# A change to a kernel

A Trainium2 kernel in Tile. Each change is traced through the code before it is run; then its result is given, and at the end why.

## The inputs

From the reference program:

~~~python
D_MODEL = 2048
BATCH = 1
SEQ = 256
DEPTH = 1
HEAD_DIM = 128
NSA_HEADS = 8
NSA_KV_HEADS = 2
CMP_LEN = 32
CMP_STRIDE = 16
CMP_HIDDEN = 2 * HEAD_DIM
SEL_BLOCK = 64
SEL_TOP_N = 16
NSA_WINDOW = 512
NSA_Q_CHUNK = 64
SWA_HEADS = 8
SWA_KV_HEADS = 2
SWA_WINDOW = 128
MOBA_HEADS = 8
MOBA_KV_HEADS = 2
MOBA_BLOCK = 256
MOBA_TOP_K = 3
MOBA_Q_CHUNK = 16
BAND_BLOCK = 128
N_BUCKETS = 32
BUCKET_MAX_DIST = 128
TOTAL_HEADS = NSA_HEADS + SWA_HEADS + MOBA_HEADS
N_BRANCHES = 3
MIX_WIDTH = NSA_HEADS * HEAD_DIM
D_FF = 4 * D_MODEL
RMS_EPS = 1e-6
NEG_INF = -1e30
FORCE_SCORE = 1e30
TINY = 1e-30
SPLIT_POINTS = tuple(int(v) for v in np.cumsum(SPLIT_SIZES)[:-1])
D_IN = sum(SPLIT_SIZES)
DEPTH_2 = 2
CHUNK = 64
Q_BLOCK = 128
NORM_EPS = 1e-6
A_HEADS = 8
A_HEAD_DIM = 128
IDX_HEADS = 16
IDX_DIM = 64
TOPK_MAX = 256
POOL_WINDOWS = (2, 4, 8, 16)
POOL_GROUP = 256
POOL_WIDTH = POOL_GROUP * len(POOL_WINDOWS)
C_HEADS = 8
Q_LORA = 512
KV_LORA = 256
QK_NOPE = 128
QK_ROPE = 64
def setup_inputs(seed=0):
    out = dict(first_inputs(seed))
    for name, value in second_inputs(seed + 1).items():
        if name != "x":
            out[name + "_2"] = value
    return out
def setup_inputs(seed=0):
    import zlib
    import numpy as np
    out = dict(_drawn_inputs(seed))
    spreads = {}
    factors = {'swa_sinks': 4.01,
     'norm_mix': 3.519,
     'q_norm_g_2': 8.0,
     'kv_norm_g_2': 4.335,
     'lru_ba_2': 200.0,
     'lru_bx_2': 153.408,
     'lru_conv_b_2': 64.0,
     'lru_wa_2': 35.768,
     'lru_lambda_2': 26.432,
     'lru_conv_w_2': 8.0,
     'lru_wx_2': 8.0}
    for name, (base, spread) in spreads.items():
        noise = np.random.default_rng([zlib.crc32(name.encode()), seed]).standard_normal(out[name].shape)
        drawn = base * np.exp(spread * noise) if base else spread * noise
        out[name] = jnp.asarray(drawn.astype(out[name].dtype))
    for name, factor in factors.items():
        out[name] = (out[name] * factor).astype(out[name].dtype)
    return out
~~~

## The kernel

This version passes the check below. Parts that the changes do not touch are left out, as marked.

~~~python
# ... lines 1 to 5 stand in the diff
import concourse.tile as tile
from concourse import mybir
from concourse.bass_utils import run_bass_kernel_spmd
F32 = mybir.dt.float32
F32R = mybir.dt.float32r
BF16 = mybir.dt.bfloat16
I32 = mybir.dt.int32
AF = mybir.ActivationFunctionType
ALU = mybir.AluOpType
AX = mybir.AxisListType
P = 128
T = 256
DM = 2048
KT = DM // P
# ... lines 20 to 28 stand in the diff
    groups = []
    fs = list(fs)
    ks = ks or list(range(k0, k0 + nk))
    if nk >= 16:
        while head and len(fs) >= 4:
            four, fs = fs[:4], fs[4:]
            flat = [(k, f) for k in ks for f in four]
            groups.append((four, [flat[i:i + 16] for i in range(0, len(flat), 16)]))
            head = False
        for f in fs:
            flat = [(k, f) for k in ks]
            groups.append(([f], [flat[i:i + 16] for i in range(0, len(flat), 16)]))
    else:
        per = 16 // nk
        for i in range(0, len(fs), per):
# ... lines 44 to 48 left out
            groups.append((some, [flat]))
    return groups
def pack_w(w, groups):
# ... lines 52 to 54 left out
    for _, chunks in groups:
        for ch in chunks:
            ks = np.array([k for k, _ in ch])
            fs = np.array([f for _, f in ch])
            outs.append(t[ks, :, fs, :].transpose(1, 0, 2).reshape(P, len(ch) * P))
# ... lines 60 to 113 left out
GA = chunk_specs(16, [8, 9, 10, 11, 12, 13, 16, 17] + list(range(0, 8)))
# ... lines 115 to 127 left out
GCD = chunk_specs(16, list(range(7, 15)) + list(range(7)) + list(range(15, 23)))
GQU = chunk_specs(4, range(12))
GKU = chunk_specs(2, range(8))
def host_arrays(i):
# ... lines 132 to 154 left out
    cw1 = np.asarray(i["cmp_w1"])[0].reshape(2, 4, 8, P, 256)
# ... lines 156 to 177 left out
    a["wCD"] = pack_w(cols, GCD)
# ... lines 179 to 188 left out
    v = {"norm_mix": i["norm_mix"][0], "norm_mlp": i["norm_mlp"][0], "norm_final": i["norm_final"],
# ... lines 190 to 204 left out
class Kern:
    def __init__(self, ctx, tc, I, out, dbg=None, stop=None):
        self.tc, self.nc, self.I, self.out = tc, tc.nc, I, out
        self.dbg_out = dbg or {}
        self.stop = stop
        tp = lambda name, **k: ctx.enter_context(tc.tile_pool(name=name, **k))
        self.cp = tp("cp", bufs=1)
        self.wp = tp("wp", bufs=2)
        self.ap = tp("ap", bufs=NACT)
        self.ep = tp("ep", bufs=2)
        self.sp = tp("sp", bufs=4)
        self.dp = tp("dp", bufs=1, space=bass.MemoryType.DRAM)
# ... lines 217 to 223 stand in the diff
    def act_tile(self, dt=F32, name="a"):
        return self.ap.tile([P, 512], dt, tag="act", name=name, bufs=NACT)
    def tmp(self, w=T, tag="u", bufs=4, dt=F32):
        return self.ep.tile([P, w], dt, tag=tag, name=tag, bufs=bufs)
    def small(self, w, tag, bufs=3):
        return self.sp.tile([P, w], F32, tag=tag, name=tag, bufs=bufs)
# ... lines 230 to 232 left out
        return self.pp.tile([P, 512], F32, tag="ps", name="ps_s", bufs=2)
# ... lines 234 to 236 left out
        return self.pp.tile([P, 512], F32, tag="po", name="ps_o", bufs=1)
    def vec(self, name, f):
        o, w = VEC[name]
        return self.vecs[:, o + f:o + f + 1]
# ... lines 241 to 260 stand in the diff
            self.nc.sync.dma_start(q[i], ap[:, i * 512:(i + 1) * 512])
        return q
    def raw_chunk(self, ap, w=2048):
# ... lines 264 to 284 stand in the diff
        fs, chunks = group
# ... lines 286 to 299 stand in the diff
                first, last = seen[f] == 0, seen[f] == tot[f] - 1
                mm = nc.tensor.matmul
                if f in direct:
                    mm(ps[f][:, 0:T], lhsT=h, rhs=x[:, 0:T], start=first, stop=False)
                    mm(ps[f][:, 0:T], lhsT=h, rhs=x[:, T:2 * T], start=False, stop=False)
                    mm(ps[f][:, 0:T], lhsT=l, rhs=x[:, 0:T], start=False, stop=last)
                elif first:
                    mm(ps[f], lhsT=h, rhs=x, start=True, stop=False)
                    mm(ps[f][:, T:2 * T], lhsT=l, rhs=x[:, 0:T], start=False, stop=last)
                else:
                    mm(ps[f][:, T:2 * T], lhsT=l, rhs=x[:, 0:T], start=False, stop=False)
                    mm(ps[f], lhsT=h, rhs=x, start=False, stop=last)
                seen[f] += 1
        out = []
        for f in fs:
            e = evac(f, ps[f])
            if e is not None and next(e, e) is not e:
                out.append(e)
# ... lines 318 to 321 left out
    def linear(self, groups, w, a, evac, k0=0, norm=None, rate=0.0, c=0, direct=()):
        rest = []
        for i, g in enumerate(groups):
            n = len(g[1])
            early = norm is not None and i < 2
            some = self.group(g, [w[c + j] for j in range(n)], a, evac, k0, norm.pre if early and i == 0 else None,
                              direct, early)
            c += n
            if early:
                rest += some
                if i == 0:
                    norm.stats()
                if i == min(1, len(groups) - 1):
                    norm.finish()
                    for e in rest:
# ... lines 337 to 342 stand in the diff
            self.credit -= 1.0
            while self.side:
                try:
                    next(self.side[0])
# ... lines 347 to 349 left out
    def drain_to(self, left):
        while len(self.side) > left:
            for _ in self.side.pop(0):
                pass
    def drain(self):
        while self.side:
            for _ in self.side[0]:
# ... lines 357 to 359 left out
    def sum_ps(self, ps, out=None):
        t0 = self.tmp(tag="t0", bufs=3)
        self.nc.scalar.copy(t0, ps[:, T:2 * T])
        u = self.tmp(tag="u", bufs=4) if out is None else out
        self.tt(u, ps[:, 0:T], t0, ADD)
        return u
    def linear_tok(self, w, nk, cols, ngrp, a, evac, rate=0.0):
# ... lines 367 to 370 left out
        for g in range(ngrp):
            ps = {(th, s): self.acc_ps() for th in range(2) for s in range(sub)}
            for c in range(nk // per):
                wh, wl = self.chunk(w[ci])
                ci += 1
                for kk in range(per):
                    k = c * per + kk
                    st, sp = k == 0, k == nk - 1
                    for th in range(2):
                        h = a[k][:, th * P:(th + 1) * P]
                        l = a[k][:, T + th * P:T + (th + 1) * P]
                        for s in range(sub):
                            o = kk * cols + s * 512
                            nc.tensor.matmul(ps[th, s], lhsT=h, rhs=wh[:, o:o + 512], start=st, stop=False)
                            nc.tensor.matmul(ps[th, s], lhsT=h, rhs=wl[:, o:o + 512], start=False, stop=False)
                            nc.tensor.matmul(ps[th, s], lhsT=l, rhs=wh[:, o:o + 512], start=False, stop=sp)
                if c < nk // per - 1:
                    self.step(rate)
            for (th, s), p in ps.items():
                evac(th, g * sub + s, p)
            self.step(rate)
    def narrow(self, w_ap, n, a, sel):
        nc = self.nc
        raw = self.raw_chunk(w_ap, KT * n)
        ps = self.s_ps()
        for i in range(2):
            wt = self.act_tile(F32R, "wnar")
            r3 = raw[:, i * 8 * n:(i + 1) * 8 * n].rearrange("p (k n) -> p k n", n=n)
            w3 = wt[:, :16 * n].rearrange("p (k n) -> p k n", n=2 * n)
            nc.scalar.copy(w3[:, :, 0:n], r3)
            self.tt(w3[:, :, n:2 * n], r3, w3[:, :, 0:n].bitcast(F32), SUB)
# ... lines 402 to 407 left out
        for th in range(2):
            for part in range(2):
                o = part * T + th * P
                nc.tensor.matmul(po[:, th * n:(th + 1) * n], lhsT=z[0:2 * n, o:o + P],
                                 rhs=self.cst[0:2 * n, sel:sel + n], start=(part == 0), stop=(part == 1))
        return po
    def stat(self, st, src, scale=None):
        sq = self.tmp(tag="sq", bufs=3)
        if scale is None:
            self.nc.scalar.activation(sq, src, AF.Square)
        else:
            self.nc.scalar.activation(sq, src, AF.Square, scale=scale)
        if st[1] is not None:
            if st[0] is None:
                st[0] = self.ep.tile([P, T], F32, tag="nacc", name="nacc", bufs=2)
                self.nc.gpsimd.tensor_copy(st[0], st[1])
            else:
                self.tt(st[0], st[0], st[1], ADD, self.nc.gpsimd)
        st[1] = sq
# ... lines 427 to 445 stand in the diff
        return r
    def over_partitions(self, r, warm=0):
# ... lines 448 to 454 stand in the diff
        if warm:
# ... lines 456 to 468 stand in the diff
            pass
# ... lines 470 to 493 stand in the diff
        return n
    def softmax(self, qk, row, add, sink=None, gate=None, guard=True):
        nc = self.nc
        ps = self.s_ps()
        n = len(qk)
        for i, (q, k) in enumerate(qk):
            nc.tensor.matmul(ps[:, 0:T], lhsT=q[:, P:T], rhs=k, start=(i == 0), stop=(i == n - 1))
        for i, (q, k) in enumerate(qk):
            nc.tensor.matmul(ps[:, T:T + P], lhsT=q[:, 0:P], rhs=k[:, 0:P], start=(i == 0), stop=(i == n - 1))
        lg = self.tmp(384, "lg", 2)
        mx, den = self.small(2, "mx"), self.small(2, "den")
        add1, add0 = add
        self.stt(lg[:, 0:T], ps[:, 0:T], row[:, 1:2], add1, MUL, ADD)
        self.stt(lg[:, T:T + P], ps[:, T:T + P], row[:, 0:1], add0, MUL, ADD)
        nc.vector.tensor_reduce(out=mx[:, 1:2], in_=lg[:, 0:T], axis=AX.X, op=MAX, negate=True)
        nc.vector.tensor_reduce(out=mx[:, 0:1], in_=lg[:, T:T + P], axis=AX.X, op=MAX, negate=True)
        if sink is not None:
            self.ts(mx, mx, sink[1], None, MIN)
# ... lines 512 to 514 left out
        if sink is not None:
            es = self.small(2, "es")
            nc.scalar.activation(es, mx, AF.Exp, bias=sink[0])
            self.tt(den, den, es, ADD)
        if guard:
            self.ts(den, den, TINY, None, MAX)
        rd = self.small(2, "rd")
        nc.vector.reciprocal(rd, den)
        if gate is not None:
            self.tt(rd, rd, gate, MUL)
        self.ts(p[:, 0:T], p[:, 0:T], rd[:, 1:2], None, MUL)
        self.ts(p[:, T:T + P], p[:, T:T + P], rd[:, 0:1], None, MUL)
        return p
    def after(self, ins):
        return self.tc.issue_after(ins.ins)
    def softmax_blocks(self, qk, row, bm, box):
        nc = self.nc
        ps = self.s_ps()
        for i, (q, k) in enumerate(qk):
            nc.tensor.matmul(ps[:, 0:T], lhsT=q[:, P:T], rhs=k, start=(i == 0), stop=False)
        nc.tensor.matmul(ps[:, P:T], lhsT=bm[:, 0:P], rhs=bm[:, P:T], start=False, stop=True)
        for i, (q, k) in enumerate(qk):
            nc.tensor.matmul(ps[:, T:T + P], lhsT=q[:, 0:P], rhs=k[:, 0:P], start=(i == 0), stop=False)
        nc.tensor.matmul(ps[:, T:T + P], lhsT=bm[:, 0:P], rhs=bm[:, P:T], start=False, stop=True)
        mx, den, rd = self.small(2, "mx"), self.small(2, "den"), self.small(2, "rd")
        p = self.tmp(384, "p", 2)
        for th, a, e in ((1, 0, T), (0, T, T + P)):
            nc.vector.tensor_reduce(out=mx[:, th:th + 1], in_=ps[:, a:e], axis=AX.X, op=MAX, negate=True)
        self.tt(mx, mx, row, MUL)
        for th, a, e in ((1, 0, T), (0, T, T + P)):
            with self.after(box["last"]):
                box["exp"] = nc.scalar.activation(p[:, a:e], ps[:, a:e], AF.Exp, bias=mx[:, th:th + 1],
                                                  scale=row[:, th:th + 1], accum_out=den[:, th:th + 1])
        nc.vector.reciprocal(rd, den)
        for th, a, e in ((1, 0, T), (0, T, T + P)):
            self.ts(p[:, a:e], p[:, a:e], rd[:, th:th + 1], None, MUL)
        return p
    def transposed(self, p):
        nc = self.nc
        pt = self.t_ps()
        for o, s in ((0, T), (P, 0), (2 * P, P)):
            nc.tensor.transpose(pt[:, o:o + P], p[:, s:s + P], self.ident)
        pts = self.tmp(384, "pts", 2)
        nc.scalar.copy(pts, pt[:, 0:384])
# ... lines 559 to 563 left out
    def heads(self, units):
        units = list(units)
        p, pts = {}, {}
        for i in range(len(units) + 2):
# ... lines 568 to 573 left out
            yield
    def out_split(self, po, dname=None):
        a = self.act_tile(F32R, "o")
        self.nc.scalar.copy(a[:, 0:T], po[:, 0:T])
        self.tt(a[:, T:2 * T], po[:, 0:T], a[:, 0:T].bitcast(F32), SUB)
        return a
    def load_x(self, pairs=range(8)):
        if pairs[0] == 0:
            self.x, self.x2 = [], []
        for i in pairs:
            t = self.act_tile(name="x")
            self.nc.sync.dma_start(t, self.I["xT"][i])
            self.x2.append(t)
            self.x += [t[:, 0:T], t[:, T:2 * T]]
    def setup(self):
        nc, I = self.nc, self.I
        self.ones = self.cp.tile([P, P], F32, tag="ones", name="ones")
        nc.gpsimd.memset(self.ones, 1.0)
# ... lines 592 to 600 stand in the diff
        nc, I = self.nc, self.I
        nc.sync.dma_start(self.cst, I["cst"])
        nc.sync.dma_start(self.vecs[:, 16:NVEC], I["vecs"][:, 16:NVEC])
    def bias_tables(self):
        nc, I = self.nc, self.I
# ... lines 606 to 620 left out
    def repeat_bias(self, h):
        with self.tc.issue_after(self.loaded.ins):
            self.nc.sync.dma_start(self.rep[h // 8][h % 8], self.gd[h:h + 1, :].to_broadcast([P, 512]))
    def toeplitz(self, h, t=None):
        if t is None:
# ... lines 626 to 632 left out
    def put(self, store, i, ps, rb=None, name="z"):
# ... lines 634 to 636 left out
        if rb is None:
            self.sum_ps(ps, d)
        else:
            u = self.sum_ps(ps)
            yield
            self.tt(d, u, rb.rb, MUL)
        return d
    def tok_evac(self, store, r, name):
        def ev(th, g, ps):
            store[th, g] = self.act_tile(name=name)
            self.nc.scalar.activation(store[th, g], ps, AF.Copy, scale=r[:, th:th + 1])
        return ev
    def compress(self, kc, vc):
        nc, I, half = self.nc, self.I, self.half
# ... lines 651 to 656 left out
        for kv, src in ((0, kc), (1, vc)):
            blk = [self.act_tile(F32R, "blk")[:, :480].rearrange("p (l m) -> p l m", l=8) for _ in range(4)]
            for n in range(2):
                s = src[:, n * T:(n + 1) * T]
                win = bass.AP(tensor=s.tensor, offset=s.offset, ap=[s.ap[0], [1, 32], [16, 15]])
                pe = cpos[:, kv * 32:(kv + 1) * 32].unsqueeze(2).to_broadcast([P, 32, 15])
                bt = self.act_tile(name="bt")
                b3 = bt[:, :480].rearrange("p (l c) -> p l c", l=32)
                self.tt(b3, win, pe, ADD)
                for i, b in enumerate(blk):
                    hi, src3 = b[:, :, n * 15:(n + 1) * 15], b3[:, i * 8:(i + 1) * 8, :]
                    nc.scalar.copy(hi, src3)
# ... lines 669 to 681 stand in the diff
                    low = (hp[0:30, 0:256], blk[c][:, l8, 0:30], wl[:, w])
                    for i, (o, lhs, rhs) in enumerate((big, low) if l == 0 else (low, big)):
                        nc.tensor.matmul(o, lhsT=lhs, rhs=rhs, start=(l == 0 and i == 0), stop=(l == 31 and i == 1))
                yield
            hs = self.act_tile(name="hsum")
            nc.vector.tensor_copy(hs[0:60, 0:256], hp[0:60, 0:256])
            h2 = self.s_ps()
            for jh in range(2):
                nc.tensor.matmul(h2[:, jh * 30:(jh + 1) * 30], lhsT=hs[0:60, jh * P:(jh + 1) * P],
                                 rhs=self.cst[0:60, C_S30:C_S30 + 30], start=True, stop=True)
            hid = self.cp.tile([P, 2, 30], F32, tag=f"hid{kv}", name=f"hid{kv}")
            nc.scalar.activation(hid.rearrange("p j m -> p (j m)"), h2[:, 0:60], AF.Gelu_apprx_tanh)
            ps = self.s_ps()
            if kv == 0:
# ... lines 696 to 712 left out
            yield
    def scores_cmp(self, qa, rs, gs, toe, box):
# ... lines 715 to 718 left out
        for th in range(2):
# ... lines 720 to 729 left out
            for i in range(4):
                bias = toe[i].rearrange("p (h s) -> p h s", h=2)[:, :, s0:T:16]
                self.stt(l3[:, 2 * i:2 * i + 2, 0:nk], p3[:, 2 * i:2 * i + 2, 0:nk], rs[:, th:th + 1], bias, MUL, ADD)
            mx = self.small(8, "mxc", 1)
            nc.vector.tensor_reduce(out=mx, in_=l3, axis=AX.X, op=MAX)
            self.tt(l3, l3, mx.unsqueeze(2).to_broadcast([P, 8, 15]), SUB)
# ... lines 736 to 741 left out
            den = self.small(8, "denc", 1)
            nc.vector.tensor_reduce(out=den, in_=e3, axis=AX.X, op=ADD)
            self.ts(den, den, TINY, None, MAX)
            rd = self.small(8, "rdc", 1)
# ... lines 746 to 748 left out
        yield
        pct = box["pct"] = self.act_tile(name="pct")
        pt = self.t_ps()
        for g in range(2):
            for th in range(2):
                nc.tensor.transpose(pt[:, g * T + th * P:g * T + (th + 1) * P],
                                    pc[:, th * T + g * P:th * T + (g + 1) * P], self.ident)
        nc.scalar.copy(pct, pt)
# ... lines 757 to 774 stand in the diff
        self.bias_tables()
        toe = {}
        def bias_a():
            for h in range(8):
                self.repeat_bias(h)
                if h % 2:
                    yield
# ... lines 782 to 785 left out
            yield
        self.side = [self.compress(kv[0], kv[1]), bias_a()]
        self.linear(GA[2:], I["wA"], hs, a_evac, c=c, rate=0.6)
        va = {}
        self.linear_tok(I["wAv"], KT, 512, 1, hs, self.tok_evac(va, r, "va"), rate=0.6)
        ga = self.narrow(I["wAg"], 24, hs, C_S24)
        gs = self.cp.tile([P, 2, 24], F32, tag="gs", name="gs")
        for th in range(2):
            nc.scalar.activation(gs[:, th, :], ga[:, th * 24:(th + 1) * 24], AF.Sigmoid, scale=r[:, th:th + 1])
        oa, ob, oc = [], [], []
        box = {}
        def unit_a(h, m):
            g, b = h // 4, 32 * (h % 4)
            kk, tb = (kv[2] if m == 1 else kv[4]), half(toe, h)
            def first():
                return self.softmax([(half(qa, h), kk[:, g * T:(g + 1) * T])], rs, (tb, tb[:, P:T]),
                                    gate=gs[:, :, h * 3 + m])
            def second(pts):
                if m == 1:
                    box["po"] = self.o_ps()
                    nc.tensor.matmul(box["po"][:, 0:T], lhsT=self.vcr[b:b + 32, g, :],
                                     rhs=box["pct"][b:b + 32, g * T:(g + 1) * T], start=True, stop=False)
                po, vo = box["po"], (m - 1) * 256 + g * P
                self.pv(po, va[0, 0][:, vo:vo + P], va[1, 0][:, vo:vo + P], pts, False, m == 2)
                if m == 2:
                    oa.append(self.out_split(po))
# ... lines 812 to 814 left out
            return first, second
        def heads_a():
            yield from self.scores_cmp(qa, rs, gs, toe, box)
            yield from self.heads(unit_a(h, m) for h in range(8) for m in (1, 2))
        qb, kb, qc, kc, vbc = {}, {}, {}, {}, {}
        def plain(q, k):
            def ev(f, ps):
# ... lines 822 to 824 left out
            return ev
        self.side.append(heads_a())
        self.linear(GB, I["wB"], hs, plain(qb, kb), rate=1.0)
# ... lines 828 to 834 left out
        def units_bc(o, q, k, vo, h0, sinks):
            def unit(h):
                g = h // 4
                def first():
# ... lines 839 to 851 left out
        for m, o in enumerate((oa, ob, oc)):
# ... lines 853 to 855 left out
            self.linear(GG[m * 16:(m + 1) * 16], I["wG"], hs,
                        lambda f, ps: self.put(gt, f - m * 16, ps, n, name="gt"), c=m * 16, rate=0.625)
# ... lines 858 to 860 left out
            def y_evac(f, ps):
# ... lines 862 to 867 left out
                if m == 1:
                    self.tt(a, a, y, ADD)
                else:
                    self.tt(y, a, y, ADD)
                    s16[f] = self.act_tile(F32R, "s16")
                    self.split(s16[f], y)
            self.linear(GY, I["wY"][m], o, y_evac)
            if m == 0:
                acc = gt
            if m == 1:
                self.load_x()
        def res_evac(f, ps):
            self.tt(self.x[f], self.x[f], self.sum_ps(ps), ADD)
        self.linear(GSQ, I["wO"], s16, res_evac)
        self.dump("x1")
        n = self.normed("norm_mlp")
        for hf in range(2):
            hid = []
            def up_evac(f, ps):
                u = self.sum_ps(ps)
                yield
                self.tt(u, u, n.rb, MUL)
                self.stt(u, u, 0.0, u, MAX, MUL)
                a = self.act_tile(F32R, "hid")
                self.split(a, u)
                hid.append(a)
            self.linear(GUP[hf], I[f"wU{hf}"], n.hs, up_evac, norm=n if hf == 0 else None)
            self.linear(GDN[hf], I[f"wD{hf}"], hid, res_evac, k0=32 * hf)
        self.dump("x2")
    def normed_twice(self, g1, g2):
# ... lines 898 to 901 left out
        n.hs, st, st2 = [], [None, None], [None, None]
        gg = self.small(KT, "gg", 1)
        a, b = VEC[g1][0], VEC[g2][0]
        self.tt(gg, self.vecs[:, a:a + KT], self.vecs[:, b:b + KT], MUL)
        def pre(f):
            t = k.act_tile(F32R, "hs")
            k.split(t, k.x[f], gg[:, f:f + 1])
            n.hs.append(t)
# ... lines 910 to 917 stand in the diff
            n.rb1 = k.over_partitions(r1)[1]
        def rest():
            for f in range(KT):
                k.nc.scalar.activation(k.x[f], k.x[f], AF.Copy, scale=k.vec(g1, f))
                k.tt(k.x[f], k.x[f], n.rb1, MUL, k.nc.gpsimd)
                if f % 2:
                    yield
        n.pre, n.finish, n.rest, n.stats = pre, finish, rest, lambda: None
# ... lines 926 to 932 stand in the diff
            else:
                if f % 2 == 0:
# ... lines 935 to 945 stand in the diff
            self.tt(ts[f], self.half(m, f), pb, MUL)
        nc.scalar.copy(rb, pb)
        def add(f, last=False):
            if f in ts:
                self.tt(self.x[f], self.x[f], ts[f], ADD)
                return
            t, d = self.tmp(), self.half(m, f)
            if last:
                e = nc.gpsimd if f % 3 == 2 else None
                self.tt(t, d, rb, MUL, e)
                self.tt(self.x[f], self.x[f], t, ADD, e)
            else:
                self.tt(t, d, rb, MUL, nc.gpsimd if f % 3 == 2 else None)
                self.tt(self.x[f], self.x[f], t, ADD, nc.gpsimd)
        return add
    def ffn(self, l, before):
        nc, I = self.nc, self.I
        n = self.normed(f"ffn_pre{l}", before)
        hid, gate = [], {}
        def ev(f, ps):
            u = self.sum_ps(ps)
            yield
            self.tt(u, u, n.rb, MUL)
            c = self.tmp(tag="cv", bufs=4)
            nc.scalar.activation(c, u, AF.Identity, bias=self.vec(f"cb{l}", f), scale=self.vec(f"cw{l}2", f))
            self.stt(c[:, 1:T], u[:, 0:T - 1], self.vec(f"cw{l}1", f), c[:, 1:T], MUL, ADD)
            self.stt(c[:, 2:T], u[:, 0:T - 2], self.vec(f"cw{l}0", f), c[:, 2:T], MUL, ADD)
# ... lines 973 to 975 left out
            else:
                self.tt(c, c, gate[f - 32], MUL)
                a = self.act_tile(F32R, "hid")
                self.split(a, c)
                hid.append(a)
        self.linear(GF_UP, I[f"wFU{l}"], n.hs, ev, norm=n)
        return self.out_linear(GF_DN, I[f"wFD{l}"], hid, f"ffn_post{l}")
    def mixer_ab(self):
        nc, I, half = self.nc, self.I, self.half
        n = self.normed_twice("norm_final", "mix_pre0")
        hs = n.hs
        qi, q, k, u8, ki = {}, {}, {}, {}, {}
        def ev(f, ps):
# ... lines 989 to 1003 left out
        for th in range(2):
            self.ts(wi[:, th], wp[:, th * 16:(th + 1) * 16], r[:, th:th + 1], (64 ** -0.5) * (16 ** -0.5), MUL, MUL)
        msk = self.act_tile(name="msk")[:, 0:384]
        def select():
# ... lines 1008 to 1024 left out
            for a, e in ((T, T + P), (0, T)):
                for it in range(8):
                    t8 = self.small(8, "t8")
# ... lines 1028 to 1037 left out
        def unit(h):
            def first():
# ... lines 1040 to 1081 left out
        last = None
        for i, g in enumerate(POOL_ORDER):
# ... lines 1084 to 1088 left out
            last = this
# ... lines 1090 to 1096 left out
    def rotary(self):
        nc = self.nc
        pi = self.act_tile(I32, "posi")[:, 0:T]
        nc.sync.dma_start(pi, self.I["pos"].to_broadcast([P, T]))
        rp = self.act_tile(name="rp")
        ang, kk = rp[:, 0:T], rp[:, T:2 * T]
        nc.vector.tensor_copy(ang, pi)
        self.ts(ang, ang, self.cst[:, C_FR:C_FR + 1], None, MUL)
        magic = 12582912.0
        self.ts(kk, ang, 1.0 / (2 * math.pi), magic, MUL, ADD)
        self.ts(kk, kk, magic, None, SUB)
        rest = 2 * math.pi
        for part in range(4):
            if part < 3:
                e = math.floor(math.log2(abs(rest)))
                cpart = math.floor(rest * 2.0 ** (7 - e)) * 2.0 ** (e - 7)
            else:
                cpart = float(np.float32(rest))
            rest -= cpart
            self.stt(ang, kk, -cpart, ang, MUL, ADD)
        fpi = float(np.nextafter(np.float32(math.pi), np.float32(0)))
        self.ts(ang, ang, fpi, -fpi, MIN, MAX)
        cssn = self.act_tile(name="cssn")
        cs, sn = cssn[:, 0:T], cssn[:, T:2 * T]
        nc.scalar.activation(sn, ang, AF.Sin, scale=self.cst[:, C_SG:C_SG + 1])
        self.stt(kk, ang, -1.0, ang, MUL, MAX)
        self.ts(kk, kk, -1.0, math.pi / 2, MUL, ADD)
        last = nc.scalar.activation(cs, kk, AF.Sin)
        swap = self.act_tile(name="swap")[:, 0:P]
        for i in range(4):
            nc.gpsimd.tensor_copy(swap[:, i * 32:(i + 1) * 32], self.ident[:, (i ^ 1) * 32:(i ^ 1) * 32 + 32])
        def rope(x, o):
            ps = self.s_ps()
            nc.tensor.matmul(ps[:, 0:T], lhsT=swap, rhs=x, start=True, stop=True)
            t = self.tmp()
            self.tt(t, ps[:, 0:T], sn, MUL)
            self.tt(o, x, cs, MUL)
            return self.tt(o, o, t, ADD)
        return rope, last
    def lru_decay(self):
        nc = self.nc
        lo, lw = VEC["lam"]
        lam = self.vecs[:, lo:lo + lw]
        ab = self.small(8, "lab", 1)
        self.stt(ab, lam, -1.0, lam, MUL, MAX)
        ex = self.small(8, "lex", 1)
        nc.scalar.activation(ex, ab, AF.Exp, scale=-1.0)
        z = self.small(8, "lz", 1)
        self.ts(z, ex, 2.0, None, ADD)
        nc.vector.reciprocal(z, z)
        self.tt(z, z, ex, MUL)
        z2 = self.small(8, "lz2", 1)
        self.tt(z2, z, z, MUL)
        s8 = self.cp.tile([P, 8], F32, tag="s8", name="s8")
        self.ts(s8, z2, 1.0 / 17, 1.0 / 15, MUL, ADD)
        for n in (13, 11, 9, 7, 5, 3, 1):
            self.tt(s8, s8, z2, MUL)
            self.ts(s8, s8, 1.0 / n, None, ADD)
        self.tt(s8, s8, z, MUL)
        self.ts(ab, lam, -1.0, 0.0, MUL, MAX)
        self.stt(s8, s8, 2.0, ab, MUL, ADD)
        self.ts(s8, s8, -8.0, None, MUL)
# ... lines 1159 to 1164 stand in the diff
        stq, stk = [None, None], [None, None]
        def conv(i):
            if i % 2 == 0:
                xc[i // 2] = self.act_tile(name="xc")
            x, o = half(xl, i), half(xc, i)
# ... lines 1170 to 1176 stand in the diff
                    self.tt(o[:, d:T], o[:, d:T], u[:, d:T], ADD, nc.gpsimd)
                else:
                    self.stt(o[:, d:T], x[:, 0:T - d], self.vec(f"lcw{t}", i), o[:, d:T], MUL, ADD)
        def ev(f, ps):
            if f < 4:
                self.stat(stq, (yield from self.put(cq, f, ps, n, name="cq")))
            elif f < 6:
                self.stat(stk, (yield from self.put(ckv, f - 4, ps, n, name="ckv")))
            elif f < 7:
                yield from self.put(kx, 0, ps, n, name="kx")
            elif f < 15:
                yield from self.put(xl, f - 7, ps, n, name="xl")
                conv(f - 7)
            else:
# ... lines 1191 to 1197 stand in the diff
                rqk[key] = self.norm_of(st, n_ * P)
                for f in range(n_):
                    a = self.act_tile(F32R, "hqk")
                    self.split(a, half(src, f), self.vec(gname, f))
                    dst.append(a)
                yield
            box["rope"](half(kx, 0), kr)
        c = self.linear(GCD[:5], I["wCD"], hs, ev, norm=n)
# ... lines 1206 to 1214 stand in the diff
                ps = self.s_ps()
                for j in range(2):
                    nc.tensor.matmul(ps[:, j * T:(j + 1) * T], lhsT=lw[j * 2 + i // 4][:, i % 4 * P:(i % 4 + 1) * P],
                                     rhs=half(xc, i), start=True, stop=True)
                with self.after(last):
                    nc.scalar.activation(half(gr, i), ps[:, 0:T], AF.Sigmoid, bias=self.vec("lba", i))
                    sg = nc.scalar.activation(half(gi, i), ps[:, T:2 * T], AF.Sigmoid, bias=self.vec("lbx", i))
                self.tt(half(gi, i), half(gi, i), half(xc, i), MUL, nc.gpsimd)
                if i % 2:
                    yield
            for i in range(8):
# ... lines 1226 to 1228 left out
                with self.after(sg):
                    nc.scalar.activation(a, th, AF.Exp, scale=s8[:, i:i + 1])
                    tn = nc.scalar.activation(th, th, AF.Tanh, scale=s8[:, i:i + 1])
                a2 = self.tmp()
                nc.scalar.activation(a2, a, AF.Square)
                self.stt(th, a2, 1.0, th, ADD, MUL)
                if i % 2:
                    yield
            for i in range(8):
                sq, th = self.tmp(tag="cv", bufs=4), half(gr, i)
                self.ts(sq, th, -1.0, 2.0 ** -116, MUL, MAX)
                with self.after(tn):
                    box["last"] = nc.scalar.activation(sq, sq, AF.Sqrt)
                self.stt(th, th, -(2.0 ** -116), sq, ALU.is_le, MUL)
                self.tt(half(gi, i), half(gi, i), th, MUL, nc.gpsimd)
# ... lines 1244 to 1253 stand in the diff
        self.linear(GKU, I["wKU"], hk, lambda f, ps: self.put(kn, f, ps, rqk["k"], name="kn"))
        self.linear_tok(I["wKV"], 2, 1024, 1, hk, self.tok_evac(v, rqk["k"].r, "v"))
        qr = {}
        for i in range(4):
            if i % 2 == 0:
                qr[i // 2] = self.act_tile(name="qr")
            rope_end = box["rope"](half(qn, 8 + i), half(qr, i))
        rs = self.cp.tile([P, 2], F32, tag="rs", name="rs3")
        self.ts(rs, rqk["q"].r, 192 ** -0.5, None, MUL)
        bm = self.act_tile(BF16, "bm")
        nc.gpsimd.tensor_copy(bm[:, 0:P], self.ident)
        nc.gpsimd.tensor_copy(bm[:, P:2 * P], self.cst[:, C_CM + T:C_CM + T + P])
        o16 = []
        def unit(h):
            b = 64 * (h % 2)
            def first():
                qk = [(half(qn, h), half(kn, h)), (half(qr, h // 2)[b:b + 64, :], kr[b:b + 64, :])]
                return self.softmax_blocks(qk, rs, bm, box)
            def second(pts):
# ... lines 1273 to 1275 left out
                o16.append(self.out_split(po))
                with self.after(rope_end):
                    nc.vector.tensor_tensor_scan(out=half(gr, h), data0=half(at, h), data1=half(gi, h), initial=0.0,
                                                 op0=MUL, op1=ADD)
            return first, second
        def gelu(i, before):
            y = half(yg, i)
            with self.after(before):
                return nc.scalar.activation(y, y, AF.Gelu_apprx_tanh)
# ... lines 1285 to 1291 stand in the diff
            if i > 1:
                gelu(i, box["exp"])
            y = half(yg, i)
            self.tt(y, half(gr, i), y, MUL)
            a = self.act_tile(F32R, "dl")
            self.split(a, y)
            o16.append(a)
# ... lines 1299 to 1305 left out
    def run(self):
        self.setup()
        self.block1()
        add = self.mixer_ab()
        add = self.ffn(0, add)
        self.dump("x5")
        add = self.mixer_cd(add)
        self.dump("x6")
        add = self.ffn(1, add)
        for f in range(KT):
            add(f, True)
            if f % 2:
                self.nc.sync.dma_start(self.out[f // 2], self.x2[f // 2])
def build(nc, arrays, dbg=None, stop=None):
    I = {n: nc.dram_tensor(n, a.shape, mybir.dt.from_np(a.dtype), kind="ExternalInput").ap() for n, a in arrays.items()}
    out = nc.dram_tensor("outT", (8, P, 512), F32, kind="ExternalOutput").ap()
    D = {n: nc.dram_tensor(n, s, F32, kind="ExternalOutput").ap() for n, s in (dbg or {}).items()}
    with tile.TileContext(nc, schedule_with_timeline_sim=True) as tc, ExitStack() as ctx:
        Kern(ctx, tc, I, out, D, stop).run()
def kernel(**inputs):
# ... lines 1326 to 1330 left out
    return np.ascontiguousarray(o.transpose(3, 0, 2, 1).reshape(1, T, DM))
~~~

## The check

Each version is built for the chip and then run in the instruction-level simulator with its race detector on. The run must end, and the outputs must be finite and agree with the reference within bounds. A version can fail by a data race, a semaphore race, a deadlock, NaN or inf, wrong values, a read of memory that it has not written, or a refusal by the build. The simulator fills memory that was never written with NaN and refuses most reads of bytes that still belong to an earlier tile. Tile gives a tile its slot at its first write; tiles of one tag take their slots in the order in which the code first writes them, while other ready work may be reordered; a deadlock over slots is found when the kernel is built.

## Change 1, to the kernel above

~~~diff
--- before.py
+++ after.py
@@ -1,5 +1,5 @@
 import math
-from contextlib import ExitStack
+from contextlib import ExitStack, nullcontext
 import numpy as np
 import concourse.bacc as bacc
 import concourse.bass as bass
@@ -20,9 +20,8 @@
 NEG = -1e30
 TINY = 1e-30
 NACT = 56
-POOL_TAPS = 2
-YG, YR, YH, RR = 14, 1.0, 2.0, 1.7
-WARM = (24, 3, 5)
+ORDERED = {mybir.EngineType.Activation, mybir.EngineType.DVE}
+WARM = (14, 3, 5)
 EPS = 1e-6
 ADD, SUB, MUL, MAX, MIN = ALU.add, ALU.subtract, ALU.mult, ALU.max, ALU.min
 def chunk_specs(nk, fs, k0=0, head=True, ks=None):
@@ -217,7 +216,8 @@
         ps = bass.MemoryType.PSUM
         self.pp = tp("pp", bufs=1, space=ps)
         self.side, self.credit = [], 0.0
-        self.first = True
+        self.chain, self.splits = [], []
+        self.first = 2
     def dbg(self, name, ap):
         if name in self.dbg_out:
             self.nc.sync.dma_start(self.dbg_out[name], ap)
@@ -241,20 +241,23 @@
     def tt(self, out, a, b, op, eng=None):
         return (eng or self.nc.vector).tensor_tensor(out=out, in0=a, in1=b, op=op)
     def stt(self, out, a, s, b, op0, op1):
-        self.nc.vector.scalar_tensor_tensor(out=out, in0=a, scalar=s, in1=b, op0=op0, op1=op1)
+        return self.nc.vector.scalar_tensor_tensor(out=out, in0=a, scalar=s, in1=b, op0=op0, op1=op1)
     def ts(self, out, a, s1, s2, op0, op1=None):
         if op1 is None:
             return self.nc.vector.tensor_scalar(out=out, in0=a, scalar1=s1, scalar2=None, op0=op0)
         else:
             self.nc.vector.tensor_scalar(out=out, in0=a, scalar1=s1, scalar2=s2, op0=op0, op1=op1)
-    def split(self, a, src, g=None):
+    def split(self, a, src, g=None, quick=False):
         nc = self.nc
         if g is None:
             nc.scalar.copy(a[:, 0:T], src)
             self.tt(a[:, T:2 * T], src, a[:, 0:T].bitcast(F32), SUB)
         else:
-            nc.scalar.activation(a[:, 0:T], src, AF.Copy, scale=g)
-            self.stt(a[:, T:2 * T], src, g, a[:, 0:T].bitcast(F32), MUL, SUB)
+            if quick:
+                high = self.ts(a[:, 0:T], src, g, None, MUL)
+            else:
+                high = nc.scalar.activation(a[:, 0:T], src, AF.Copy, scale=g)
+            return high, self.stt(a[:, T:2 * T], src, g, a[:, 0:T].bitcast(F32), MUL, SUB)
     def quarters(self, ap, name):
         q = [self.act_tile(name=name) for _ in range(4)]
         for i in range(4):
@@ -264,21 +267,27 @@
         raw = self.wp.tile([P, 2048], F32, tag="raw", name="raw", bufs=3)
         self.nc.sync.dma_start(raw[:, :w], ap)
         return raw
-    def chunk(self, ap, parts=1):
+    def chunk(self, ap, before=(), behind=None):
         nc = self.nc
         raw = self.wp.tile([P, 2048], F32, tag="raw", name="raw", bufs=3)
         wh = self.wp.tile([P, 2048], F32R, tag="wh", name="wh", bufs=2)
         wl = self.wp.tile([P, 2048], F32R, tag="wl", name="wl", bufs=2)
+        parts = max(1, len(before))
         n = 2048 // parts
         if parts == 1 or not self.first:
             self.loaded = nc.sync.dma_start(raw, ap)
         for i in range(parts):
             s = slice(i * n, (i + 1) * n)
+            if before:
+                before[i]()
             if parts > 1 and self.first:
                 nc.sync.dma_start(raw[:, s], ap[:, s])
-            nc.scalar.copy(wh[:, s], raw[:, s])
-            self.tt(wl[:, s], raw[:, s], wh[:, s].bitcast(F32), SUB)
-        self.first = False
+            with ExitStack() as later:
+                for ins in behind[i] if behind else ():
+                    later.enter_context(self.after(ins))
+                nc.scalar.copy(wh[:, s], raw[:, s])
+                self.tt(wl[:, s], raw[:, s], wh[:, s].bitcast(F32), SUB)
+        self.first = max(0, self.first - 1)
         return wh, wl
     def group(self, group, aps, a, evac, k0=0, pre=None, direct=(), late=False):
         nc = self.nc
@@ -286,14 +295,11 @@
         ps = {f: self.acc_ps() for f in fs}
         seen = {f: 0 for f in fs}
         tot = {f: sum(1 for c in chunks for _, g in c if g == f) for f in fs}
-        done = set()
-        for ch, ap in zip(chunks, aps):
-            wh, wl = self.chunk(ap, 1 if pre is None else 4)
-            if pre is not None:
-                for k, _ in ch:
-                    if k not in done:
-                        done.add(k)
-                        pre(k - k0)
+        for c, (ch, ap) in enumerate(zip(chunks, aps)):
+            new = [] if pre is None else sorted({k for k, _ in ch})
+            with self.tc.manual_schedule(engines=ORDERED) if new and self.first else nullcontext():
+                wh, wl = self.chunk(ap, [lambda k=k: pre(k - k0) for k in new],
+                                    self.behind() if c == 1 and self.chain else None)
             for j, (k, f) in enumerate(ch):
                 h, l = wh[:, j * P:(j + 1) * P], wl[:, j * P:(j + 1) * P]
                 x = a[k - k0]
@@ -337,6 +343,10 @@
                         next(e, None)
             self.step(rate)
         return c
+    def behind(self):
+        out = [list(ins) for ins in self.chain] + [list(self.splits[1])] * 4
+        self.chain = []
+        return out[:4]
     def step(self, rate):
         self.credit += rate
         while self.credit >= 1.0:
@@ -427,19 +437,23 @@
     def mean_sq(self, st, n, r=None):
         nc = self.nc
         ps = self.s_ps()
-        for i in range(2):
+        for i, part in enumerate(st):
             for th in range(2):
-                nc.tensor.matmul(ps[:, 2 * i + th:2 * i + th + 1], lhsT=st[i][:, th * P:(th + 1) * P],
+                nc.tensor.matmul(ps[:, 2 * i + th:2 * i + th + 1], lhsT=part[:, th * P:(th + 1) * P],
                                  rhs=self.ones[:, 0:1], start=True, stop=True)
-        ms0 = self.small(2, "ms0")
-        self.ts(ms0, ps[:, 0:2], 1.0 / n, EPS if r is None else 0.0, MUL, ADD)
         ms = self.small(2, "ms")
-        self.stt(ms, ps[:, 2:4], 1.0 / n, ms0, MUL, ADD)
+        last = self.ts(ms, ps[:, 0:2], 1.0 / n, EPS if r is None else 0.0, MUL, ADD)
+        if len(st) > 1:
+            ms0, ms = ms, self.small(2, "ms0")
+            last = self.stt(ms, ps[:, 2:4], 1.0 / n, ms0, MUL, ADD)
         if r is not None:
             self.tt(ms, ms, r, MUL)
             self.tt(ms, ms, r, MUL)
             self.ts(ms, ms, EPS, None, ADD)
-        return ms
+        return ms, last
+    def summed(self, st):
+        self.tt(st[0], st[0], st[1], ADD, self.nc.gpsimd)
+        return st[:1]
     def rsqrt(self, ms):
         r = self.small(2, "r", bufs=6)
         self.nc.gpsimd.tensor_tensor(out=r, in0=ms, in1=self.mhalf, op=ALU.pow)
@@ -448,7 +462,7 @@
         nc = self.nc
         dg = self.tmp(tag="sq", bufs=3)
         for th in range(2):
-            self.ts(dg[:, th * P:(th + 1) * P], self.ident, r[:, th:th + 1], None, MUL)
+            last = self.ts(dg[:, th * P:(th + 1) * P], self.ident, r[:, th:th + 1], None, MUL)
         pb = self.s_ps()
         nc.tensor.matmul(pb[:, 0:T], lhsT=self.ones, rhs=dg, start=True, stop=True)
         rb = self.ep.tile([P, T], F32, tag="rb", name="rb", bufs=3)
@@ -456,13 +470,13 @@
             self.warm(warm, dg)
         else:
             nc.scalar.copy(rb, pb[:, 0:T])
-        return pb[:, 0:T], rb
+        return pb[:, 0:T], rb, last
     def warm(self, n, a, w=T):
         ps = self.t_ps()
         for i in range(n):
             self.nc.tensor.matmul(ps[:, 0:w], lhsT=a[:, 0:P], rhs=a, start=True, stop=True)
     def rstd(self, st, n):
-        r = self.rsqrt(self.mean_sq(st, n))
+        r = self.rsqrt(self.mean_sq(self.summed(st), n)[0])
         return r, self.over_partitions(r)[1]
     def norm_of(self, st, width):
         class N:
@@ -470,24 +484,25 @@
         n = N()
         n.r, n.rb = self.rstd(st, width)
         return n
-    def normed(self, gname, before=None, at_once=False):
+    def normed(self, gname, before=None):
         k = self
         class N:
             pass
         n = N()
-        n.hs, st = [], [None, None]
+        n.hs, n.splits, st = [], [], [None, None]
         def pre(f):
             if before is not None:
                 before(f)
             a = k.act_tile(F32R, "hs")
-            k.split(a, k.x[f], k.vec(gname, f))
+            n.splits.append(k.split(a, k.x[f], k.vec(gname, f), f == 0 and bool(k.chain)))
+            k.splits = n.splits
             n.hs.append(a)
-            if before is None or at_once:
+            if before is None:
                 k.stat(st, k.x[f])
         def finish():
             n.r, n.rb = k.rstd(st, DM)
         def stats():
-            if before is not None and not at_once:
+            if before is not None:
                 for f in range(KT):
                     k.stat(st, k.x[f])
         n.pre, n.finish, n.stats = pre, finish, stats
@@ -592,9 +607,10 @@
         self.mhalf = self.cp.tile([P, 2], F32, tag="mhalf", name="mhalf")
         nc.gpsimd.memset(self.mhalf, -0.5)
         self.warm(WARM[0], self.ones, P)
+        nc.scalar.copy(self.small(2, "t8"), self.ones[:, 0:2])
         self.vecs = self.cp.tile([P, NVEC], F32, tag="vecs", name="vecs")
         nc.sync.dma_start(self.vecs[:, 0:16], I["vecs"][:, 0:16])
-        self.load_x(range(2))
+        self.load_x(range(1))
         self.cst = self.cp.tile([P, C_END], F32, tag="cst", name="cst")
         self.ident = self.cst[:, C_ID:C_ID + P]
     def late_setup(self):
@@ -669,13 +685,13 @@
                     self.tt(b[:, :, 30 + n * 15:45 + n * 15], src3, hi.bitcast(F32), SUB)
             hp = self.s_ps()
             for c in range(4):
-                raw = self.raw_chunk(I["cw1"][kv * 4 + c])
+                raw = self.quarters(I["cw1"][kv * 4 + c], "cwr")
                 for l8 in range(8):
                     l = c * 8 + l8
                     w = slice(l8 % 2 * 256, (l8 % 2 + 1) * 256)
                     if l8 % 2 == 0:
                         wh, wl = self.act_tile(F32R, "cwh"), self.act_tile(F32R, "cwl")
-                        two = raw[:, l8 * 256:(l8 + 2) * 256]
+                        two = raw[l8 // 2]
                         nc.scalar.copy(wh, two)
                         self.tt(wl, two, wh.bitcast(F32), SUB)
                     big = (hp[0:60, 0:256], blk[c][:, l8, 0:60], wh[:, w])
@@ -757,18 +773,21 @@
     def block1(self):
         nc, I, half = self.nc, self.I, self.half
         def early(f):
-            if f % 4 == 0 and f < 12:
-                self.load_x(range(f // 2 + 2, f // 2 + 4))
+            if f in (1, 3, 5, 7):
+                self.load_x([(f + 1) // 2])
+            if f == 8:
+                self.load_x(range(5, 8))
             if f == 8:
                 self.late_setup()
-        n = self.normed("norm_mix", early, True)
+        n = self.normed("norm_mix", early)
         hs = n.hs
         qa, kv = {}, {}
         def a_evac(f, ps):
             if f < 8:
                 return self.put(qa, f, ps, name="qa")
             return self.put(kv, f - 8, ps, n, name="kva")
-        c = self.linear(GA[:2], I["wA"], hs, a_evac, norm=n)
+        with self.tc.manual_schedule(engines={mybir.EngineType.SP}):
+            c = self.linear(GA[:2], I["wA"], hs, a_evac, norm=n)
         r = n.r
         rs = self.cp.tile([P, 2], F32, tag="rs", name="rs")
         self.ts(rs, r, 128 ** -0.5, None, MUL)
@@ -910,8 +929,8 @@
             k.stat(st, k.x[f])
             k.stat(st2, k.x[f], k.vec(g1, f))
         def finish():
-            r1 = k.rsqrt(k.mean_sq(st, DM))
-            r2 = k.rsqrt(k.mean_sq(st2, DM, r1))
+            r1 = k.rsqrt(k.mean_sq(k.summed(st), DM)[0])
+            r2 = k.rsqrt(k.mean_sq(k.summed(st2), DM, r1)[0])
             n.r = k.small(2, "r", bufs=6)
             k.tt(n.r, r1, r2, MUL)
             n.rb = k.over_partitions(n.r)[1]
@@ -926,7 +945,7 @@
         return n
     def out_linear(self, groups, w, a, gname):
         nc = self.nc
-        m, st = {}, [None, None]
+        m, st, last = {}, [None, None], []
         def ev(f, ps):
             if f == KT - 1:
                 d, src = self.half(m, f), ps[:, 0:T]
@@ -935,11 +954,12 @@
                     m[f // 2] = self.act_tile(name="m")
                 d = src = self.sum_ps(ps, self.half(m, f))
             self.stat(st, src)
-            nc.scalar.activation(d, src, AF.Copy, scale=self.vec(gname, f))
+            last.append(nc.scalar.activation(d, src, AF.Copy, scale=self.vec(gname, f)))
         self.linear(groups, w, a, ev, direct=(KT - 1,))
-        ms = self.mean_sq(st, DM)
+        ms, mean = self.mean_sq(st, DM)
         self.warm(WARM[1], st[1])
-        pb, rb = self.over_partitions(self.rsqrt(ms), WARM[2])
+        pb, rb, spread = self.over_partitions(self.rsqrt(ms), WARM[2])
+        self.chain = [(last[-1], mean), (last[-1], spread)]
         ts = {}
         for f in range(2):
             ts[f] = self.tmp()
@@ -1159,6 +1179,9 @@
         return s8
     def mixer_cd(self, before):
         nc, I, half = self.nc, self.I, self.half
+        box = {}
+        s8 = self.lru_decay()
+        box["rope"], last = self.rotary()
         n = self.normed("mix_pre1", before)
         hs = n.hs
         cq, ckv, kx, xl, yg, xc = {}, {}, {}, {}, {}, {}
@@ -1170,7 +1193,7 @@
             nc.scalar.activation(o, x, AF.Identity, bias=self.vec("lcb", i), scale=self.vec("lcw3", i))
             for t in range(3):
                 d = 3 - t
-                if t < POOL_TAPS:
+                if t == 0:
                     u = self.tmp(tag="cv", bufs=4)
                     nc.gpsimd.tensor_scalar(out=u[:, d:T], in0=x[:, 0:T - d], scalar1=self.vec(f"lcw{t}", i),
                                             scalar2=None, op0=MUL)
@@ -1191,7 +1214,6 @@
                 yield from self.put(yg, f - 15, ps, n, name="yg")
         kr = self.act_tile(name="kr")[:, 0:T]
         rqk, hq, hk = {}, [], []
-        box = {}
         def latents():
             yield
             for key, st, n_, src, gname, dst in (("q", stq, 4, cq, "q_norm", hq), ("k", stk, 2, ckv, "kv_norm", hk)):
@@ -1206,9 +1228,6 @@
         gr, gi, at = {}, {}, {}
         lw = self.quarters(I["lruw"], "lw")
         def recurrence():
-            s8 = self.lru_decay()
-            box["rope"], last = self.rotary()
-            yield
             for i in range(8):
                 if i % 2 == 0:
                     gr[i // 2], gi[i // 2] = (self.act_tile(name=nm) for nm in ("gr", "gi"))
@@ -1244,10 +1263,10 @@
                 if i % 2:
                     yield
         self.side = [recurrence()]
-        c = self.linear(GCD[5:12], I["wCD"], hs, ev, c=c, rate=RR)
+        c = self.linear(GCD[5:12], I["wCD"], hs, ev, c=c, rate=1.3)
         self.drain()
         self.side = [latents()]
-        c = self.linear(GCD[12:YG], I["wCD"], hs, ev, c=c, rate=YR)
+        c = self.linear(GCD[12:14], I["wCD"], hs, ev, c=c, rate=1.0)
         self.drain()
         qn, kn, v = {}, {}, {}
         self.linear(GQU, I["wQU"], hq, lambda f, ps: self.put(qn, f, ps, name="qn"))
@@ -1285,7 +1304,7 @@
         for i in range(2):
             box["last"] = gelu(i, box["last"])
         self.side = [self.heads(unit(h) for h in range(8))]
-        c = self.linear(GCD[YG:19], I["wCD"], hs, ev, c=c, rate=YH)
+        c = self.linear(GCD[14:19], I["wCD"], hs, ev, c=c, rate=2.0)
         self.drain()
         self.linear(GCD[19:20], I["wCD"], hs, ev, c=c)
         for i in range(8):
~~~

### Trace

1. The diff, in order.
   - The import gains `nullcontext`. `POOL_TAPS`, `YG`, `YR`, `YH` and `RR` go, `ORDERED` arrives, and `WARM[0]` drops from 24 to 14.
   - `__init__` adds `chain` and `splits`, and `first` becomes 2.
   - `stt` returns its instruction. `split` gains `quick` and returns a pair.
   - `chunk` takes `before` callbacks and `behind` edges (tags raw, wh, wl).
   - `group` calls `pre` inside `chunk`, partly under `manual_schedule`. `behind()` is new.
   - `mean_sq` loops over `st` and returns a pair. `summed` is new. `over_partitions` returns three values.
   - `normed` defers its statistics whenever `before` is given.
   - `setup` writes a `t8` tile and loads one x pair.
   - `compress` reads act tiles instead of raw.
   - `early` gets a new load plan, and block1's first linear runs under an SP manual schedule.
   - `out_linear` records `chain`.
   - `mixer_cd` hoists `lru_decay` and `rotary`. Tap 1 moves to `stt`, and rates become literals.

2. Do the removed constants leave readers? The printed uses of `POOL_TAPS`, `RR`, `YR`, `YG` and `YH` are all replaced. `YG` was 14, so `GCD[12:14]` and `GCD[14:19]` are the same slices. Only the 1.7 rate becomes 1.3.

3. Could a helper return None where an instruction is needed? `ts` returns only when `op1 is None`. In `mean_sq`, `last = self.ts(..., MUL, ADD)` is therefore None. With two entries in `st`, `last = self.stt(...)` overwrites it. `out_linear` passes the two-entry `st`, so `mean` is real, and every other caller takes `[0]`. The `ts` calls in `over_partitions` and in `quick` pass no `op1` and do return. `last[-1]` is a ScalarE activation. All entries of `chain` have `.ins`.

4. Are the sums still right? `summed` adds `st[1]` into `st[0]` on GpSimd, both fp32 SBUF tiles, legal there. It needs `st[0]` to exist, that is, two `stat` calls. The smallest case is `stk` with f=4 and 5, which gives two. Each `finish` and `norm_of` sums each `st` pair once. `out_linear` does not sum and reads columns 0:2 and 2:4 as before. In the swap, `ms0` names the tile already written and the new `ms` is the output, so no unwritten byte is read.

5. The first group, by hand. `GA[0]` is four features over 16 k, hence four chunks of 4 k.
   - c=0: `first`=2, `new`=[0,1,2,3], `parts`=4, n=512. `pre(i)` runs, then the DMA, copy and subtraction of slice i.
   - c=1: `first`=1, same form.
   - c=2: `first`=0, so `self.loaded` is set by the whole DMA, and `pre` runs for 8..11.
   - c=3: 12..15.

   The four slices cover all 2048 columns. `hs` is appended in k order before the matmul reads `a[k - k0]`. `loaded` exists before `repeat_bias` reads it.

6. Is each x pair loaded before it is split? Setup gives x[0], x[1]. f=1 appends x[2], x[3]; f=3 gives 4, 5; f=5 gives 6, 7; f=7 gives 8, 9; f=8 gives 10..15. `before(f)` precedes the use of `k.x[f]`, so f=2 finds x[2] and f=15 finds x[15]. `pairs[0] == 0` holds only in setup, so the lists are not reset. `vecs[:, 0:16]` was loaded for the gains; `late_setup` at f=8 precedes the first use of `ident` in `finish`.

7. Deferred statistics in block1: `stats()` is called at i=0, after all 16 `pre` calls and before `finish` at i=1. It reads x tiles that nothing rewrites until `load_x` at m=1 creates new ones. The sums are complete.

8. Can the forced orders form a cycle? SP is held to code order. Its DMAs in this linear are x pairs, raw slices, `cst` and `vecs`. raw has three slots, so chunk 3's load waits for chunk 0's copies, whose inputs came from earlier SP DMAs. ScalarE and VectorE are in code order for two chunks only; every operand is produced earlier in the code, wh and wl have two slots, and these are the first two chunks. Code order satisfies each of these edges. Nesting `manual_schedule` is builder behaviour that the printed lines do not settle.

9. Edges in later groups: `behind()` is evaluated at c=1, when `splits` holds the four pairs from c=0. With two chain entries it gives four lists: (last, mean), (last, spread), splits[1], splits[1]. Indices 0..3 match four parts. Each edge runs from an instruction already traced to a later one on the same engine, so none points backwards. `chain` is nonempty at `pre(0)`, so `quick` applies at f=0 only. It is cleared at c=1. Block1 and `mixer_ab` find it empty.

10. `quick` writes the high half as F32R with a VectorE `tensor_scalar` and a [P,1] scalar, all in SBUF. `wl` is already an F32R tile written by VectorE. The low half subtracts the stored high value, so the product is kept.

11. Do act slots overflow at 56? In `compress`, `quarters` takes four [P,512] tiles for 2048 columns, and `raw[l8 // 2]` with l8 = 0, 2, 4, 6 picks 0..3, the same columns as before. Live there: hs 16, kv 4, qa 4, va 2, blk 4, cwr 4, cwh and cwl 2 to 4, and a few left-out names, around 40; x has been released after its stats. The omitted lines make this approximate, with room left.

12. The hoist in `mixer_cd`: `rotary` takes posi, rp, cssn and swap, with x 8 and m 8 live, and keeps cssn and swap. With hs 16 that is 34. In the recurrence the set is about x 8, hs 16, the two, cq 2, ckv 1, kx 1, xc 4, gr 4, gi 4, at 4, lw 4 = 50, and the two were already held at that point. `box`, `s8` and `last` are set before the closures read them; no printed line in `recurrence` rebinds them.

13. Does the rate 1.3 break an order? The seven groups of `GCD[5:12]` give about 9 steps against 12 yields, and `self.drain()` finishes the rest. xc comes from features 7..14 in `GCD[:5]`, complete before. Tap 1 on VectorE computes the same sum from the same slices.

14. The `t8` write in setup uses a [P,2] tile of a tag later sized 8; the tag takes the maximum, and `ones` is written before. Harmless. No PSUM tag changes.

15. Weighing: no certain fault appears. The riskiest new access is the x read in `pre` under the new load plan, closed by `if f in (1, 3, 5, 7)` loading one pair ahead. Next are the extra act tiles in `compress` and the nested manual schedules, where a slot deadlock would be the possible failure. The forecast is that the version passes.

Verdict before the run: it passes the check (chance of passing: 83 in 100).

### Result

The version passed the check.

## Why change 1 passed

A near version read memory that it had not written, or went out of bounds:

~~~text
RuntimeError: Attempt to read data for sbuf tensor yg_22962 (id: 3156) accessed memory that's potentially conflicting with
  - m_21483 (line 227, 
~~~

From that version to this one:

~~~diff
--- before.py
+++ after.py
@@ -22,6 +22,4 @@
 NACT = 56
 ORDERED = {mybir.EngineType.Activation, mybir.EngineType.DVE}
-POOL_TAPS = 1
-YG, YR, YH, RR = 13, 1.0, 2.0, 1.3
 WARM = (14, 3, 5)
 EPS = 1e-6
@@ -1196,5 +1194,5 @@
             for t in range(3):
                 d = 3 - t
-                if t < POOL_TAPS:
+                if t == 0:
                     u = self.tmp(tag="cv", bufs=4)
                     nc.gpsimd.tensor_scalar(out=u[:, d:T], in0=x[:, 0:T - d], scalar1=self.vec(f"lcw{t}", i),
@@ -1266,8 +1264,8 @@
                     yield
         self.side = [recurrence()]
-        c = self.linear(GCD[5:12], I["wCD"], hs, ev, c=c, rate=RR)
+        c = self.linear(GCD[5:12], I["wCD"], hs, ev, c=c, rate=1.3)
         self.drain()
         self.side = [latents()]
-        c = self.linear(GCD[12:YG], I["wCD"], hs, ev, c=c, rate=YR)
+        c = self.linear(GCD[12:14], I["wCD"], hs, ev, c=c, rate=1.0)
         self.drain()
         qn, kn, v = {}, {}, {}
@@ -1307,5 +1305,5 @@
             box["last"] = gelu(i, box["last"])
         self.side = [self.heads(unit(h) for h in range(8))]
-        c = self.linear(GCD[YG:19], I["wCD"], hs, ev, c=c, rate=YH)
+        c = self.linear(GCD[14:19], I["wCD"], hs, ev, c=c, rate=2.0)
         self.drain()
         self.linear(GCD[19:20], I["wCD"], hs, ev, c=c)
~~~

The easiest place to break is the first two gelus after the attention setup: `for i in range(2): box["last"] = gelu(i, box["last"])` reads `half(yg, 0)` and `half(yg, 1)`. Those halves are written by `ev` for features 15 and 16, through `self.put(yg, f - 15, ...)`. `GCD` puts features 7 to 14 in its first 5 groups, 0 to 6 in the next 7, and 15 to 22 in groups 12 to 19. So `GCD[12:14]` produces exactly features 15 and 16 before the gelus, and both halves of `yg[0]` hold data.

In the near version `YG` is 13. `GCD[12:13]` gives feature 15 only, and feature 16 comes in `GCD[YG:19]`, after `gelu(1, ...)` in the code. The second half of that tile is then read while its bytes still belong to an `m` tile of `out_linear`, another user of the `act` tag. The message names this pair, `yg` reading over `m`. The deciding rule is the check's, shown by the message: most reads of bytes that still belong to an earlier tile are refused, this one among them. The count of two groups comes from the code.

The conv tap and the 1.3 rate have the same values in both versions. Behaviour on a chip is not run.

The trace in hindsight. The forecast was right. Step 2 came nearest: it showed that `GCD[12:14]` and `GCD[14:19]` are the slices that the earlier kernel used. It stopped at equality with the passing code and never tied them to the two `gelu` reads, which is the real risk. One sentence of step 6 is false as written: `pairs[0] == 0` holds not only in setup but also in the `self.load_x()` call of `block1` at `m == 1`, whose default is `range(8)`. That call resets the lists on purpose, as step 7 assumes, and none of the loads in `early` starts at pair 0, so the step's conclusion stands. The result settles the open doubts of steps 8 and 11: the nested `manual_schedule` builds, and the `act` slots do not deadlock. Steps 11 and 12 rested on left-out lines for part of their slot counts, and step 8 left the builder's nesting unsettled.

To carry over. When a change moves or renames the bounds that split one list of weight groups across calls, count which output features each slice produces, and check that every consumer placed between two calls reads only features already written.
